# A change to a kernel

A Trainium2 kernel in raw Bass. Each change is traced through the code before it is run; then its result is given, and at the end why.

## The inputs

From the reference program:

~~~python
D_MODEL = 1024
BATCH = 1
SEQ = 256
DEPTH = 2
GRID_W = 64
CTX_LEN = 256
ROPE_THETA = 10000.0
NORM_EPS = 1e-6
SUBLN_EPS = 1e-5
LN_EPS = 1e-5
Q_BLOCK = 128
A_GROUPS = 8
A_WIDTH = D_MODEL // 2
A_GROUP_DIM = A_WIDTH // A_GROUPS
A_CHUNK = 128
B_HEADS = 4
B_HEAD_DIM = 64
B_V_DIM = 2 * B_HEAD_DIM
B_WIDTH = B_HEADS * B_V_DIM
B_QK = B_HEADS * 2 * B_HEAD_DIM
EVEN_IN = 3 * A_WIDTH + 2 * B_QK + 2 * B_WIDTH
EVEN_MIX = A_WIDTH + B_WIDTH
EVEN_SPLITS = (A_WIDTH, 2 * A_WIDTH, 3 * A_WIDTH, 3 * A_WIDTH + B_QK,
               3 * A_WIDTH + 2 * B_QK, 3 * A_WIDTH + 2 * B_QK + B_WIDTH)
C_HEADS = 8
C_NOPE = 128
C_ROPE = 64
C_V = 128
C_Q_RANK = 256
C_KV_RANK = 128
C_WIDTH = C_HEADS * C_V
ODD_IN = C_Q_RANK + C_KV_RANK + C_ROPE + C_WIDTH
ODD_SPLITS = (C_Q_RANK, C_Q_RANK + C_KV_RANK, C_Q_RANK + C_KV_RANK + C_ROPE)
N_EVEN = (DEPTH + 1) // 2
N_ODD = DEPTH // 2
F32 = jnp.float32
GLA_HEADS = 4
GLA_VW = D_MODEL // 2
GLA_DV = GLA_VW // GLA_HEADS
GLA_LORA = 16
def setup_inputs(seed=0):
    out = dict(first_inputs(seed))
    for name, value in second_inputs(seed + 1).items():
        if name != "x":
            out[name + "_2"] = value
    return out
def setup_inputs(seed=0):
    import zlib
    import numpy as np
    out = dict(_drawn_inputs(seed))
    spreads = {}
    factors = {'norm_w': 4.775,
     'ada_b': 3.534,
     'a_bs': 7.172,
     'a_ln_w': 7.886,
     'a_ln_b': 8.0,
     'b_lq1': 4.838,
     'b_lk1': 2.781,
     'b_lq2': 200.0,
     'b_lk2': 4.395,
     'b_subln_w': 6.906,
     'c_q_norm_w': 8.0,
     'c_kv_norm_w': 8.0,
     'gla_a_b_2': 4.827,
     'gla_norm_g_2': 4.761,
     'rwkv_w2_2': 8.0,
     'rwkv_a0_2': 3.099,
     'rwkv_k_k_2': 3.323,
     'rwkv_lnx_g_2': 2.803,
     'rwkv_lnx_b_2': 4.949}
    for name, (base, spread) in spreads.items():
        noise = np.random.default_rng([zlib.crc32(name.encode()), seed]).standard_normal(out[name].shape)
        drawn = base * np.exp(spread * noise) if base else spread * noise
        out[name] = __import__('jax').numpy.asarray(drawn.astype(out[name].dtype))
    for name, factor in factors.items():
        out[name] = (out[name] * factor).astype(out[name].dtype)
    return out
~~~

## The kernel

This version passes the check below. Parts that the changes do not touch are left out, as marked.

~~~python
import math
from contextlib import ExitStack, contextmanager
import numpy as np
import concourse.bass as bass
from concourse import mybir
F32 = mybir.dt.float32
F32R = mybir.dt.float32r
BF16 = mybir.dt.bfloat16
U32 = mybir.dt.uint32
ALU = mybir.AluOpType
ACT = mybir.ActivationFunctionType
AX_X = mybir.AxisListType.X
# ... lines 13 to 17 left out
SLOT = 2048
SLOTS = 4
WB = SLOT // KC
# ... lines 21 to 26 left out
C_H, C_N, C_R, C_V, C_Q, C_KV = 8, 128, 64, 128, 256, 128
# ... lines 28 to 49 left out
def constants():
# ... lines 51 to 64 left out
    parts["cosA"], parts["sinA"] = tiles(c), tiles(s)
# ... lines 66 to 123 left out
class Core:
    def __init__(self, nc, ctx, dram):
# ... lines 126 to 133 left out
        self.drained = {"act": self.sem("act_drained"), "dve": self.sem("dve_drained")}
# ... lines 135 to 197 left out
class Fills:
# ... lines 199 to 210 left out
    def wait_free(self, pe, n):
        if n >= BANKS:
            owner, count = self.count[n - BANKS]
            pe.wait_ge(self.k.drained[owner], count)
    def wait_drained(self, eng, n):
        owner, count = self.count[n]
        eng.wait_ge(self.k.drained[owner], count)
# ... lines 218 to 222 left out
    def drain(self, n, ins):
        ins.then_inc(self.k.drained[self.owners[n]], 1)
# ... lines 225 to 276 left out
def project(k, x, tokens, widths, outs, store, owner, low_on="pool", norm=None, loads=(), beside=None):
# ... lines 278 to 280 left out
    with nc.Block() as block:
        k.begin()
        split = Split(k, widths)
        counts, seen = [], dict(k.ndrained)
        for b in range(n):
            for i in range(len(outs(b))):
                seen[owner(b, i)] += 1
            counts.append(dict(seen))
        k.ndrained.update(seen)
        if beside:
            beside.begin(counts, loaded, 16 * len(loads))
        @block.tensor
        def _(pe):
            if norm:
                norm.tensor(pe)
            for b in range(n):
                if b >= 2:
                    for name in ("act", "dve"):
                        pe.wait_ge(k.drained[name], counts[b - 2][name])
# ... lines 300 to 321 left out
        def program(name, eng):
# ... lines 323 to 325 left out
            for b in range(-1, n):
# ... lines 327 to 333 left out
                if b >= 0 and name != "pool":
                    for i in range(len(outs(b))):
                        if owner(b, i) == name:
                            split.wait_done(eng, PARTS * b + PARTS - 1)
                            store(name, eng, b, i, k.bank[4 * (b % 2) + i]).then_inc(k.drained[name], 1)
# ... lines 339 to 360 left out
def plan_columns(k, w, c0, c1):
    for c in range(c0, c1, WB):
        n = min(WB, c1 - c)
        k.plan.append((w.rearrange("(k p) n -> p k n", p=P)[:, :, c:c + n], KC * n))
def setup(k):
# ... lines 366 to 370 left out
    with nc.Block() as block:
# ... lines 372 to 378 left out
        def _(act):
            o = CONST_AT["ident"][0]
            act.dma_start(k.ident[:, :], d["const"][:, o:o + P]).then_inc(loaded, 16)
            o = CONST_AT["ones"][0]
            act.dma_start(k.ones[:, :], d["const"][:, o:o + P]).then_inc(loaded, 16)
# ... lines 384 to 386 left out
def modulation(k, rms):
    nc = k.nc
    n = 24
    with k.room():
        cond = k.sb("silu_cond", [P, KC, 2])
        parts = k.sb("cond_parts", [P, KC, 4], F32R)
        rowed = k.sb("mod_rows", [4, n, WB])
        ready, turned = k.sem("cond_ready"), k.sem("mod_turned")
        with nc.Block() as block:
            k.begin()
            split = Split(k, [WB] * n)
# ... lines 398 to 409 left out
            def _(pe):
                pe.wait_ge(ready, 2)
                for b in range(n):
                    if 2 <= b < KC + 2:
                        rms.sum(pe, b - 2)
                    if b >= MOD_BANKS:
                        pe.wait_ge(k.drained["dve"], k.ndrained["dve"] + b - MOD_BANKS + 1)
                    for part in range(PARTS):
                        hi, lo = split.parts(pe, PARTS * b + part)
                        for c in range(KC // PARTS):
                            cc = KC // PARTS * part + c
                            pe.matmul(k.bank[b % MOD_BANKS][0:4, 0:WB], parts[:, cc, :], hi[:, c, :], start=(cc == 0), stop=False,
                                      skip_group_check=True)
                            mm = pe.matmul(k.bank[b % MOD_BANKS][0:2, 0:WB], parts[:, cc, 0:2], lo[:, c, :], start=False,
                                           stop=(cc == KC - 1), skip_group_check=True)
                        split.done(mm)
                for layer in range(2):
                    pe.wait_ge(k.drained["dve"], k.ndrained["dve"] + 12 * (layer + 1))
# ... lines 428 to 432 left out
            def _(dve):
# ... lines 434 to 436 left out
                for b in range(n + 1):
# ... lines 438 to 440 left out
                    if b >= 1:
# ... lines 442 to 444 left out
                        dve.tensor_copy(rowed[:, b - 1, :], k.bank[(b - 1) % MOD_BANKS][0:4, 0:WB]).then_inc(k.drained["dve"], 1)
# ... lines 446 to 536 left out
def project_out(k, src, tokens, update, name):
    per = 2 if tokens == T else 1
    outs = [("feature", [(0, P), (P, 2 * P)])] if per == 2 else [("feature", [(0, P)]), ("feature", [(P, 2 * P)])]
    project(k, src, tokens, [WB] * (D // WB), lambda b: outs,
# ... lines 541 to 587 left out
def rope_axial(eng, k, x, cos, sin, heads, tmp, S=None):
    S = S or k.pool
    xv = x.rearrange("p (h s e d) -> p (h s) e d", h=heads, s=2, e=2)
    tv = tmp.rearrange("p (h s e d) -> p (h s) e d", h=heads, s=2, e=2)
    x4 = x.rearrange("p (h s e d) -> p h s e d", h=heads, s=2, e=2)
    t4 = tmp.rearrange("p (h s e d) -> p h s e d", h=heads, s=2, e=2)
# ... lines 594 to 598 left out
    x3, t3 = x.rearrange("p (h d) -> p h d", h=heads), tmp.rearrange("p (h d) -> p h d", h=heads)
# ... lines 600 to 602 left out
def even_project(k, xn, proj, norm, beside, loads):
    kinds = ["gelu"] * 4 + ["silu"] * 2 + ["copy"] * 6 + ["silu"] * 2
    def store(name, eng, b, i, bank):
        func = {"gelu": ACT.Gelu, "silu": ACT.Silu, "copy": ACT.Copy}[kinds[b]]
        return copy(name, eng, proj[:, i, b * WB:b * WB + WB], bank[:, 0:WB], func)
    project(k, xn, TC, [WB] * 14, lambda b: [("token", m) for m in range(TC // P)], store,
            lambda b, i: "dve" if kinds[b] == "copy" else "act", norm=norm, beside=beside, loads=loads)
SPATIAL_AT = 7
class SpatialGating:
    def __init__(self, k, proj, wsT, row, const, mix, lam, rms):
        self.rms = rms
        self.k, self.proj, self.wsT, self.row, self.const, self.mix, self.lam = k, proj, wsT, row, const, mix, lam
        self.tmp = mix[:, 0, A_W:2 * A_W]
# ... lines 616 to 622 left out
    def begin(self, counts, loaded, n_loaded):
        self.counts, self.loaded, self.n_loaded = counts, loaded, n_loaded
    def half(self, m, s):
        return self.k.bank[4 * ((SPATIAL_AT + m) % 2) + s][:, WB:2 * WB].rearrange("p (g d) -> p g d", g=4)
# ... lines 627 to 643 left out
    def gpsimd(self, pool, b):
# ... lines 645 to 649 left out
        pool.wait_ge(k.drained["dve"], self.counts[9]["dve"])
        cos, sin = self.const("axcos")[:, m * B_D:m * B_D + B_D], self.const("axsin")[:, m * B_D:m * B_D + B_D]
        rope_axial(pool, k, self.proj[:, m, c0:c0 + 512], cos, sin, 2 * B_H, self.tmp)
        k.pool.settle(pool)
    def norm(self, dve, m):
        S, x = self.k.dve, self.vn[:, m % 2, :]
# ... lines 656 to 663 left out
        S, out = self.k.dve, self.mix[:, m, 0:A_W]
# ... lines 665 to 676 left out
    def vector(self, dve, b):
        k, S = self.k, self.k.dve
        if b == 4:
# ... lines 680 to 684 left out
            dve.wait_ge(k.drained["act"], self.counts[3]["act"])
# ... lines 686 to 697 left out
        if m == -1:
            self.norm(dve, 1)
            dve.wait_ge(k.drained["act"], self.counts[5]["act"])
# ... lines 701 to 928 left out
def odd_project(k, xn, cq, ckv, zT, norm):
# ... lines 930 to 938 left out
    project(k, xn, T, [WB, C_KV + C_R] + [WB] * 4, outs, store, lambda b, i: "dve" if b < 2 else "act", norm=norm)
def latent_norms(k, cq, ckv, row, const):
    nc = k.nc
    tmp = k.sb("odd_tmp", [P, C_Q])
    ss = k.sb("odd_ss", [P, 6])
    pooltmp = k.sb("krope_tmp", [P, C_R])
    with nc.Block() as block:
        k.begin()
        @block.gpsimd
        def _(pool):
            for m in range(4):
                kr = ckv[:, m, C_KV:C_KV + C_R]
                if m < 2:
                    rope_axial(pool, k, kr, const("axcos")[:, m * 64:m * 64 + 64], const("axsin")[:, m * 64:m * 64 + 64],
# ... lines 953 to 956 left out
        def _(dve):
            S = k.dve
            jobs = [(cq[:, m, :], "q_norm") for m in range(2)] + [(ckv[:, m, 0:C_KV], "kv_norm") for m in range(4)]
            for n, (x, w) in enumerate(jobs):
                width = x.shape[1]
                s = ss[:, n:n + 1]
                S.step(dve.tensor_tensor(tmp[:, 0:width], x, x, ALU.mult))
                S.settle(dve)
                S.step(dve.tensor_reduce(s, tmp[:, 0:width], AX_X, ALU.add))
# ... lines 966 to 1041 left out
def rotate_queries(k, qr, const):
    nc = k.nc
    tmp = k.sb("qrope_tmp", [P, 2, C_H * C_R])
    with nc.Block() as block:
        k.begin()
        def rotate(eng, S, m):
            rope_axial(eng, k, qr[:, m, :], const("axcos")[:, m * 64:m * 64 + 64], const("axsin")[:, m * 64:m * 64 + 64],
                       C_H, tmp[:, m, :], S)
# ... lines 1050 to 1071 left out
def first_block(k):
# ... lines 1073 to 1084 left out
    with k.room():
# ... lines 1086 to 1089 left out
        const = lambda name: consts[:, 0:128] if name == "axcos" else consts[:, 128:256]
        o = CONST_AT["axcos"][0]
        loads = [(rows[:, :], d["rows"].partition_broadcast(P)), (consts[:, :], d["const"][:, o:o + 256]), (wsT[:, :, :], d["a_wsT"])]
        nlam = k.sb("nlam", [P, 1])
        k.mod = k.sb("mod", [P, 2, 24, 2])
        with k.room():
# ... lines 1096 to 1098 left out
            with k.room():
                proj = k.sb("proj", [P, 4, 7 * A_W])
                with k.room():
                    xn = k.sb("xn_hi", [P, KC, TC], F32R), k.sb("xn_lo", [P, KC, TC], F32R)
                    rms.out = xn
                    even_project(k, xn, proj, rms, SpatialGating(k, proj, wsT, row, const, mix, nlam[:, :], rms), loads)
# ... lines 1105 to 1118 left out
        with k.room():
# ... lines 1120 to 1125 left out
            with k.room():
                latent_norms(k, cq, ckv, row, const)
# ... lines 1128 to 1138 left out
            with k.room():
                rotate_queries(k, qr, const)
# ... lines 1141 to 1201 left out
        k, S = self.k, self.k.dve
# ... lines 1203 to 1223 left out
def recurrent_project(k, b, loads):
# ... lines 1225 to 1234 left out
    def store(kind, eng, blk, i, bank):
        if blk < 2:
            return copy(kind, eng, b[("gq", "gk")[blk]], bank[:, :].rearrange("p (a t) -> p a t", a=2))
        if blk < 6:
            name = "gv" if blk < 4 else "gg"
            return copy(kind, eng, b[name][:, i, (blk % 2) * WB:(blk % 2) * WB + WB], bank[:, 0:WB], ACT.Silu if blk >= 4 else ACT.Copy)
# ... lines 1241 to 1247 left out
def recurrent_prepare(k, b, const):
# ... lines 1249 to 1267 left out
    with nc.Block() as block:
# ... lines 1269 to 1333 left out
        def _(dve):
# ... lines 1335 to 1357 left out
            for f in range(2):
                ins = dve.tensor_tensor_scan(b["gla"][:, f, :], const("within"), b["gla"][:, f, :], 0.0, ALU.mult, ALU.add)
# ... lines 1360 to 1375 left out
            for f in range(4):
                ins = dve.tensor_tensor_scan(b["cum"][:, f, :], const("within"), b["la"][:, f, :], 0.0, ALU.mult, ALU.add)
# ... lines 1378 to 1609 left out
                S.step(dve.tensor_tensor(b["S"][:, :, :], b["S"][:, :, :], spread(b["gdec"][:, :, last], 2, P), ALU.mult))
                S.settle(dve)
                dve.wait_ge(s3, 2 * c + 1)
                dve.tensor_tensor(b["S"][:, :, :], b["S"][:, :, :], k.bank[5][:, 0:2 * P].rearrange("p (f e) -> p f e", f=2),
                                  ALU.add).then_inc(s3_out, 1)
# ... lines 1615 to 1691 left out
def recurrent_layer(k):
    d = k.d
    c = lambda name: d["const"][:, CONST_AT[name][0]:CONST_AT[name][0] + CONST_AT[name][1]]
# ... lines 1695 to 1700 left out
    with k.room():
# ... lines 1702 to 1706 left out
        const = lambda name: cpart[:, P + 2:P + 2 + T]
# ... lines 1708 to 1712 left out
        with k.room():
# ... lines 1714 to 1722 left out
            with k.room():
# ... lines 1724 to 1741 left out
                with k.room():
                    recurrent_prepare(k, b, const)
# ... lines 1744 to 1763 left out
            load(k, "rows2", [(rows, d["rows"][n0:n1].partition_broadcast(P))])
            with k.room():
                recurrent_finish(k, b, row, mix)
        mixT = k.sb("mixT2_hi", [P, KC, T], F32R), k.sb("mixT2_lo", [P, KC, T], F32R)
        jobs = [([mix[:, m, 512 * g + P * f:512 * g + P * f + P] for f in range(4)],
                 tuple(x[:, 4 * g:4 * g + 4, m * P:m * P + P] for x in mixT)) for g in range(2) for m in range(2)]
        to_feature_major(k, jobs, "recurrent_mix", True)
        project_out(k, mixT, T, to_residual(k), "recurrent")
DSA_BLOCKS = [I_D + I_H] + [WB] * 2 + [2 * S_D] + [WB] * 4
def sparse_project(k, b, norm, loads, beside):
    def store(name, eng, blk, m, bank):
        if blk == 0:
            dst = b["kw"][:, m, 0:I_D + I_H]
        elif blk < 3:
            dst = b["qi"][:, m, (blk - 1) * WB:(blk - 1) * WB + WB]
        elif blk == 3:
            dst = b["kv"][:, m, :]
        else:
            dst = b["q"][:, m, (blk - 4) * WB:(blk - 4) * WB + WB]
        return copy(name, eng, dst, bank[:, 0:DSA_BLOCKS[blk]])
    project(k, (k.xh, k.xl), T, DSA_BLOCKS, lambda blk: [("token", 0), ("token", 1)], store,
            lambda blk, m: "dve" if blk < 4 else "act", norm=norm, loads=loads, beside=beside)
def rotate_halves(eng, S, x, heads, cos, sin, tmp, done):
    half = cos.shape[1]
    x3 = x.rearrange("p (g e) -> p g e", e=half)
    t3 = tmp[:, 0:heads * 2 * half].rearrange("p (g e) -> p g e", e=half)
    x4 = x.rearrange("p (h s e) -> p h s e", s=2, e=half)
    t4 = tmp[:, 0:heads * 2 * half].rearrange("p (h s e) -> p h s e", s=2, e=half)
    S.step(eng.tensor_tensor(t3, x3, spread(sin, 1, 2 * heads), ALU.mult))
    S.settle(eng)
    S.step(eng.tensor_tensor(x3, x3, spread(cos, 1, 2 * heads), ALU.mult))
    S.settle(eng)
    eng.tensor_tensor(x4[:, :, 0, :], x4[:, :, 0, :], t4[:, :, 1, :], ALU.subtract).then_inc(done, 1)
    eng.tensor_tensor(x4[:, :, 1, :], x4[:, :, 1, :], t4[:, :, 0, :], ALU.add).then_inc(done, 1)
class KeySelection:
    def __init__(self, k, b, const, norm, work):
        self.k, self.b, self.const, self.norm = k, b, const, norm
        flat = work.rearrange("p c t -> p (c t)")
        self.relu = flat[:, 0:8 * T].rearrange("p (n m t) -> p n m t", n=4, m=2)
        self.tmp, self.tmp_pool = work[:, KC, :], work[:, KC + 1, :]
        self.best = k.sb("best8", [P, 2, 8])
        self.rotated, self.turned, self.turned_out, self.scored, self.rectified, self.used, self.q_pool, self.q_dve, self.q_turned = (
            k.sem(n) for n in ("index_rotated", "index_turned", "index_turned_out", "index_scored", "rectified", "relu_used",
                               "q_rotated_pool", "q_rotated_dve", "q_turned"))
    def begin(self, counts, loaded, n_loaded):
        self.counts, self.loaded, self.n_loaded = counts, loaded, n_loaded
    def bank(self, n):
        return self.k.bank[(2, 6, 3, 7)[n % 4]]
    def turn(self, pe, bank, tiles):
        for i, x in enumerate(tiles):
            mm = pe.transpose(bank[:, i * P:i * P + P], x, self.k.ident[:, :])
        mm.then_inc(self.turned, 1)
    def score(self, pe, h):
        b = self.b
        r = slice(64 * (h % 2), 64 * (h % 2) + 64)
        for m in range(2):
            mm = pe.matmul(self.bank(h)[:, m * T:m * T + T], b["qiT"][r, h // 2, m * P:m * P + P], b["ki2T"][r, :], start=True, stop=True)
        mm.then_inc(self.scored, 1)
    def tensor(self, pe, blk):
        b = self.b
        qi = lambda f: [b["qi"][:, m, P * (f + i):P * (f + i) + P] for i in range(2) for m in range(2)]
        if blk == 3:
            pe.wait_ge(self.rotated, 8)
            self.turn(pe, self.bank(0), qi(0))
            self.turn(pe, self.bank(1), [b["ki2"][:, m, :] for m in range(2)])
        if blk == 4:
            pe.wait_ge(self.rotated, 16)
            self.turn(pe, self.bank(2), qi(2))
            self.turn(pe, self.bank(3), [b["kv"][:, m, 0:S_D] for m in range(2)])
            pe.wait_ge(self.turned_out, 2)
            self.score(pe, 0)
            self.score(pe, 1)
            pe.wait_ge(self.turned_out, 3)
            self.score(pe, 2)
            pe.wait_ge(self.turned_out, 4)
            self.score(pe, 3)
        if blk == 5:
            for h in range(4, I_H):
                pe.wait_ge(self.rectified, h - 3)
                self.score(pe, h)
# ... lines 1844 to 1850 stand in the diff
                mm.then_inc(self.q_turned, 1)
    def turn_out(self, act, n, dst, cols):
        act.wait_ge(self.turned, n + 1)
        src = self.bank(n)[:, 0:cols]
        if len(dst.shape) == 3:
            src = src.rearrange("p (f t) -> p f t", f=dst.shape[1])
        act.activation(dst, src, ACT.Copy).then_inc(self.turned_out, 1)
    def rectify(self, act, h):
        act.wait_ge(self.scored, h + 1)
        if h >= 4:
            act.wait_ge(self.used, 2 * (h - 3))
        act.activation(self.relu[:, h % 4, :, :], self.bank(h)[:, :].rearrange("p (m t) -> p m t", m=2), ACT.Relu).then_inc(self.rectified, 1)
    def scalar(self, act, blk):
        b = self.b
        if blk == 2:
            self.turn_out(act, 0, b["qiT"][:, 0:2, :], 2 * T)
            self.turn_out(act, 1, b["ki2T"][:, :], T)
        if blk == 3:
            self.turn_out(act, 2, b["qiT"][:, 2:4, :], 2 * T)
            self.turn_out(act, 3, b["kT"][:, :], T)
            act.wait_ge(self.norm.ready, KC)
            for h in range(4):
                self.rectify(act, h)
        if blk == 4:
            for h in range(4, I_H):
                self.rectify(act, h)
        if blk == 7:
            for j in range(4):
# ... lines 1879 to 1890 stand in the diff
                    pool.wait_ge(self.q_pool, 4 * j + 2 * m)
                rotate_halves(pool, self.k.pool, b["q"][:, m, j * WB:j * WB + WB], 2, const("cosA", m), const("sinA", m), self.tmp_pool, self.q_pool)
    def accumulate(self, dve, h):
        score = self.b["score"]
        for m in range(2):
            n = 2 * h + m
            dve.wait_ge(self.rectified, h + 1)
            r, w = self.relu[:, h % 4, m, :], self.b["wi"][:, m, h:h + 1]
            if h == 0:
                dve.tensor_scalar(score[:, m, :], r, w, None, ALU.mult).then_inc(self.used, 1)
            else:
                dve.wait_ge(self.used, n - 1)
                dve.scalar_tensor_tensor(out=score[:, m, :], in0=r, scalar=w, in1=score[:, m, :],
                                         op0=ALU.mult, op1=ALU.add).then_inc(self.used, 1)
    def choose(self, dve):
        S, const, best = self.k.dve, self.const, self.best
        score, bias = self.b["score"], self.b["bias"]
        dve.wait_ge(self.used, 2 * I_H)
        S.step(dve.tensor_tensor(score[:, :, :], score[:, :, :], const("causal"), ALU.mult))
        S.settle(dve)
        S.step(dve.tensor_tensor(score[:, :, :], score[:, :, :], const("notcausal"), ALU.add))
        S.settle(dve)
        for _ in range(TOPK // 8):
            for m in range(2):
                S.step(dve.max(best[:, m, :], score[:, m, 0:P * (m + 1)]))
            S.settle(dve)
            for m in range(2):
                x = score[:, m, 0:P * (m + 1)]
                S.step(dve.match_replace(x, best[:, m, :], x, GONE))
            S.settle(dve)
        S.step(dve.tensor_scalar(bias[:, :, :], score[:, :, :], 10 * NEG, None, ALU.is_lt))
        S.settle(dve)
        S.step(dve.tensor_tensor(bias[:, :, :], bias[:, :, :], const("causal"), ALU.mult))
        S.settle(dve)
        S.step(dve.tensor_scalar(bias[:, :, :], bias[:, :, :], -1.0, -NEG, ALU.add, ALU.mult))
    def vector(self, dve, blk):
        k, b, const, S = self.k, self.b, self.const, self.k.dve
        if blk < 4:
            dve.wait_ge(k.drained["dve"], self.counts[blk]["dve"])
        if blk == 0:
            dve.wait_ge(self.loaded, self.n_loaded)
            for m in range(2):
                x = b["kw"][:, m, 0:I_D]
                rotate_halves(dve, S, x, 1, const("cosI", m), const("sinI", m), self.tmp, self.q_dve)
                dve.wait_ge(self.q_dve, 2 * m + 2)
                for c in range(2):
                    dve.tensor_copy(b["ki2"][:, m, c * I_D:c * I_D + I_D], x).then_inc(self.rotated, 1)
                S.step(dve.tensor_scalar(b["wi"][:, m, :], b["kw"][:, m, I_D:I_D + I_H], I_H ** -0.5 * I_D ** -0.5, None, ALU.mult))
        if blk in (1, 2):
            for m in range(2):
                dve.wait_ge(self.rotated, 4 * blk + 2 * m)
                rotate_halves(dve, S, b["qi"][:, m, (blk - 1) * WB:(blk - 1) * WB + WB], 4, const("cosI", m), const("sinI", m), self.tmp, self.rotated)
        if blk == 3:
            for m in range(2):
                dve.wait_ge(self.rotated, 12 + 2 * m)
                rotate_halves(dve, S, b["kv"][:, m, 0:S_D], 1, const("cosA", m), const("sinA", m), self.tmp, self.rotated)
            S.settle(dve)
            for h in range(4):
                self.accumulate(dve, h)
        if blk == 4:
            for h in range(4, I_H):
# ... lines 1952 to 1961 stand in the diff
        b = {}
        mixT = k.sb("mixT3_hi", [P, S_H, T], F32R), k.sb("mixT3_lo", [P, S_H, T], F32R)
        with k.room():
            n0 = CONST_AT["cosA"][0]
            n1 = CONST_AT["notcausal"][0] + CONST_AT["notcausal"][1]
            cs = k.sb("consts3", [P, n1 - n0])
            def const(name, m=None):
                o, n = CONST_AT[name]
                if m is None:
                    return cs[:, o - n0:o - n0 + n].rearrange("p (m t) -> p m t", m=2)
                return cs[:, o - n0 + m * (n // 2):o - n0 + (m + 1) * (n // 2)]
            for name, shape in (("q", [P, 2, D]), ("kv", [P, 2, 2 * S_D]), ("qi", [P, 2, 512]), ("kw", [P, 2, I_D + I_H]),
                                ("ki2", [P, 2, 2 * I_D]), ("wi", [P, 2, I_H]), ("qT", [P, S_H, T]), ("kT", [P, T]),
                                ("qiT", [P, 4, T]), ("ki2T", [P, T]), ("score", [P, 2, T]), ("bias", [P, 2, T])):
                b[name] = k.sb("s_" + name, shape)
            with k.room():
                work = k.sb("ln_work", [P, KC + 2, T])
                norm = LayerNorm(k, ("ffn_g", 0), ("ffn_b", 0), "ffn0", work)
                sparse_project(k, b, norm, [(cs[:, :], d["const"][:, n0:n1])], KeySelection(k, b, const, norm, work))
            def scores_of(pe, unit, out):
                m, h = unit
                return pe.matmul(out, b["qT"][:, h, m * P:m * P + P], b["kT"][:, :], start=True, stop=True)
            def store(dve, u, bank):
                m, h = u
                t = slice(m * P, m * P + P)
                k.dve.step(dve.tensor_copy(mixT[0][:, h, t], bank))
                k.dve.settle(dve)
                return dve.tensor_tensor(mixT[1][:, h, t], bank, mixT[0][:, h, t].bitcast(F32), ALU.subtract)
            with k.room():
                attention(k, [(m, h) for m in range(2) for h in range(S_H)], T, scores_of,
                          lambda u, c: b["kv"][:, c, S_D:2 * S_D], S_D ** -0.5, lambda u: b["bias"][:, u[0], :], store, "sparse")
        project_out(k, mixT, T, to_residual(k), "sparse")
PAIR = 2
STREAM = P_N // PAIR
ROUND = SLOTS
ROUNDS = STREAM // ROUND // 2
STEPS = ROUND * PAIR
POOL_ROUNDS = 5
HALF_J = P_N // 2
GROUP = 4
SMALL = 21 * T
QUART = PART // P
def peer_source(k, layer, side, j):
    if side == "u":
        return k.d["peer_uT"][layer, bass.ds(j, PAIR)].rearrange("j p k i -> p j (k i)")
    return k.d["peer_v_2"][layer].rearrange("(i j) d -> i j d", j=P_N)[:, bass.ds(j, PAIR), :]
def peer_queries(k, qT, norm, loads):
    project(k, (k.xh, k.xl), T, [WB] * 4, lambda b: [("feature", [(0, P), (P, 2 * P)])],
            lambda name, eng, b, i, bank: copy(name, eng, qT[:, 2 * b:2 * b + 2, :], bank[:, :].rearrange("p (h t) -> p h t", h=2)),
            lambda b, i: "dve", norm=norm, loads=loads)
class Peer:
    def __init__(self, k, layer, hidden, qT, keys, iota):
        self.k, self.layer, self.hidden, self.qT, self.keys = k, layer, hidden, qT, keys
        self.o = HALF_J * T
        self.s = self.scratch(2 * 16 * P_N).rearrange("p (m i n) -> p m i n", m=2, i=16)
        self.v16 = self.scratch(512).rearrange("p (m i n) -> p m i n", m=2, i=16)
        self.i16 = self.scratch(512).bitcast(U32).rearrange("p (m i n) -> p m i n", m=2, i=16)
        self.i16f = self.scratch(512).rearrange("p (m i n) -> p m i n", m=2, i=16)
        self.cand = self.scratch(2 * P_H * 256).rearrange("p (m i n) -> p m i n", m=2, i=P_H)
        self.best = self.scratch(256).rearrange("p (m i n) -> p m i n", m=2, i=P_H)
        self.pos = self.scratch(256).bitcast(U32).rearrange("p (m i n) -> p m i n", m=2, i=P_H)
        self.half = self.scratch(512).bitcast(U32).rearrange("p (m s n) -> p m s n", m=2, s=2)
        self.halff = self.scratch(512).rearrange("p (m s n) -> p m s n", m=2, s=2)
        self.pick = self.scratch(P * 16).rearrange("p (i n) -> p i n", n=16)
        self.sums = self.scratch(16).rearrange("p (m n) -> p m n", m=2)
        self.row_of, self.col_of = (self.scratch(256).rearrange("p (m n) -> p m n", m=2) for _ in range(2))
        self.gate = self.scratch(256).rearrange("p (m i n) -> p m i n", m=2, i=P_H)
        self.rest = self.scratch(2 * T).rearrange("p (t c) -> p t c", c=2)
        self.iota = iota
        self.iota1 = k.sb("iota1", [P, P], BF16)
        at = 0
        def small(*shape):
            nonlocal at
            n = int(np.prod(shape))
            at += n
            return k.small[:, at - n:at]
        fold = lambda view, names, **sizes: view.rearrange("p (" + names + ") -> p " + names, **sizes)
        self.left = fold(small(2, GROUP, P), "g t i", g=2, t=GROUP)
        self.right = fold(small(2, GROUP, 3, HALF_J), "g t q j", g=2, t=GROUP, q=3)
        self.hot = fold(small(GROUP, HALF_J), "t j", t=GROUP)
# ... lines 2042 to 2210 left out
        k, S = self.k, self.k.dve
# ... lines 2212 to 2256 left out
        S, gate = self.k.dve, self.gate
# ... lines 2258 to 2264 left out
        k, S = self.k, self.k.dve
# ... lines 2266 to 2381 left out
def peer_layer(k, layer):
    nc, d = k.nc, k.d
    c = lambda name: d["const"][:, CONST_AT[name][0]:CONST_AT[name][0] + CONST_AT[name][1]]
# ... lines 2385 to 2484 left out
def lay_out(inputs):
# ... lines 2486 to 2508 left out
    a["const"], a["mask"] = CONST, MASK
# ... lines 2510 to 2520 left out
~~~

## The check

Each version is built for the chip and then run in the instruction-level simulator with its race detector on. The run must end, and the outputs must be finite and agree with the reference within bounds. A version can fail by a data race, a semaphore race, a deadlock, NaN or inf, wrong values, a read of memory that it has not written, or a refusal by the build. The simulator fills memory that was never written with NaN and refuses most reads of bytes that still belong to an earlier tile.

## Change 1, to the kernel above

~~~diff
--- before.py
+++ after.py
@@ -1844,7 +1844,7 @@
         if blk == 8:
             for j in range(4):
                 pe.wait_ge(self.rectified, 5 + j)
-                pe.wait_ge(*((self.q_pool, 4 * j + 4) if j < 3 else (self.q_dve, 8)))
+                pe.wait_ge(*((self.q_pool, 4 * j + 4) if j < 2 else (self.q_dve, 4 * j)))
                 for i in range(4):
                     f, m = 2 * j + i // 2, i % 2
                     mm = pe.transpose(self.bank(j)[:, i * P:i * P + P], b["q"][:, m, f * P:f * P + P], self.k.ident[:, :])
@@ -1879,12 +1879,12 @@
                 act.wait_ge(self.q_turned, j + 1)
                 self.k.act.step(act.activation(b["qT"][:, 2 * j:2 * j + 2, :], self.bank(j)[:, :].rearrange("p (f t) -> p f t", f=2), ACT.Copy))
     def gpsimd(self, pool, blk):
-        if blk not in (6, 7):
+        if blk != 6:
             return
         b, const = self.b, self.const
         pool.wait_ge(self.loaded, self.n_loaded)
         pool.wait_ge(self.norm.ready, KC)
-        for j in ((0, 1), (2,))[blk - 6]:
+        for j in range(2):
             pool.wait_ge(self.k.drained["act"], self.counts[4 + j]["act"])
             for m in range(2):
                 if j or m:
@@ -1952,10 +1952,10 @@
                 self.accumulate(dve, h)
             self.choose(dve)
         if blk == 7:
-            dve.wait_ge(k.drained["act"], self.counts[7]["act"])
-            for m in range(2):
-                dve.wait_ge(self.q_dve, 4 + 2 * m)
-                rotate_halves(dve, S, b["q"][:, m, 3 * WB:4 * WB], 2, const("cosA", m), const("sinA", m), self.tmp, self.q_dve)
+            for j, m in ((2, 0), (2, 1), (3, 0), (3, 1)):
+                dve.wait_ge(k.drained["act"], self.counts[4 + j]["act"])
+                dve.wait_ge(self.q_dve, 4 * j - 4 + 2 * m)
+                rotate_halves(dve, S, b["q"][:, m, j * WB:j * WB + WB], 2, const("cosA", m), const("sinA", m), self.tmp, self.q_dve)
 def sparse_layer(k):
     d = k.d
     with k.room():
~~~

### Trace

1. The diff, in order.
   - `KeySelection.tensor`, `blk == 8`: the wait before the transposes of group j now uses `q_pool >= 4j+4` for j = 0, 1 and `q_dve >= 4j` for j = 2, 3. It touches banks 2, 6, 3, 7 and `b["q"]`.
   - `gpsimd`: the early return now fires for every blk but 6.
   - `gpsimd`: the loop is `range(2)` instead of `((0, 1), (2,))[blk - 6]`. It touches `q_pool`, `tmp_pool` and columns of `b["q"]`.
   - `vector`, `blk == 7`: four rotations (2,0), (2,1), (3,0), (3,1) instead of two. Each waits on `drained["act"]` and on `q_dve >= 4j-4+2m`. It touches `self.tmp`, `q_dve` and `b["q"]` columns `j*WB` to `j*WB+WB`.

2. Count of `q_pool`. `rotate_halves` gives two increments per call: `eng.tensor_tensor(x4[:, :, 0, :], ...).then_inc(done, 1)` and its twin on half 1. In blk 6 the pool runs (0,0) with no wait, ending at 2. (0,1) waits 4·0+2·1 = 2 and ends at 4, (1,0) waits 4 and ends at 6, and (1,1) waits 6 and ends at 8. PE asks for 4 at j = 0 and 8 at j = 1, so both are reached. No printed wait asks for 12 any more. The old j = 2 wait on 12 went with its producer.

3. Count of `q_dve`. Blk 0 calls `rotate_halves(..., self.tmp, self.q_dve)` for m = 0, 1, each followed by `dve.wait_ge(self.q_dve, 2 * m + 2)`, so the count is 4 and has been seen by the Vector queue. In blk 7:
   - (2,0) waits 8-4+0 = 4 and ends at 6.
   - (2,1) waits 6 and ends at 8.
   - (3,0) waits 12-4 = 8 and ends at 10.
   - (3,1) waits 10 and ends at 12.

   Blks 1, 2 and 3 use `self.rotated` as `done`, so they add nothing here. PE waits 8 for j = 2 and 12 for j = 3. Both are reached and neither exceeds the total of 12.

4. Can PE's wait on 8 be met by increments of group 3 while a half of (2,1) is outstanding? Increments 9 and 10 come from (3,0), which sits behind `dve.wait_ge(self.q_dve, 8)`. At that point all eight earlier increments must have landed, so 8 means both halves of (2,0) and (2,1). The wait on 12 needs every increment. The pool side has the same shape: increments 5 and 6 are behind the wait on 4. Only one engine raises each semaphore. No ambiguous wait results.

5. Do the rotated columns match the transposes? `f, m = 2 * j + i // 2, i % 2` with column `f * P`. At j = 2, f is 4 or 5, columns 512 to 767, both m. The Vector call at j = 2 covers `2*WB` to `3*WB`. WB is 256, since `sparse_project` stores four blocks of WB into D = 1024, so that is 512 to 767. At j = 3 both sides are 768 to 1023. Groups 0 and 1 (0 to 511) remain with the pool. Every column is rotated exactly once.

6. Is the data in `b["q"]` there when the Vector engine reads group 2? Group j is written by `store` at blk 4+j, owned by act (`"dve" if blk < 4 else "act"`). The wait is `counts[4 + j]["act"]`, so counts[6] for j = 2 and counts[7] for j = 3. This is weaker than the old single wait on counts[7] for the first pair, but it names exactly the block that wrote it. ScalarE may still be storing block 7 into columns 768 to 1023 while group 2 is rotated at 512 to 767. The bytes are disjoint. Each store raises the count on its own completion through `.then_inc(k.drained[name], 1)`, and the ScalarE queue is strict FIFO according to the Trainium skill's PSUM page, so block 7's increments do not stand in for block 6's.

7. Scratch on the Vector side. `self.tmp` is `work[:, KC, :]`, T = 256 wide. `rotate_halves` uses `heads * 2 * half` columns. Two heads filling 256 columns of x gives half = 64 and 256 columns of tmp. It fits, and this is the shape group 3 already had.
   - Between calls: the next call's first write of tmp overwrites what both final operations of the previous one read. The wait on `4j-4+2m` covers both of those operations, across the j = 2 to j = 3 boundary as well (8).
   - Before (2,0): is blk 3's last use of tmp finished? Its last two operations raise `rotated` to 20 or to 16? Blk 0 gives 4 copies. Blks 1 and 2 give 4 each, reaching 12, and blk 3 gives 4, reaching 16. PE's `pe.wait_ge(self.rotated, 16)` precedes score 0, hence `scored`, `rectified`, and the Vector wait in `accumulate(dve, 0)`. Those reads are therefore complete before blk 7.

8. Could the Vector and Pool engines now meet in memory? Pool uses `work[:, KC + 1, :]` and columns 0 to 511. Vector uses `work[:, KC, :]` and columns 512 to 1023. Both only read `const("cosA", m)` and `const("sinA", m)`. The Vector queue waited for `self.loaded` in blk 0, and the pool keeps its own wait on `loaded` and `norm.ready`. The moved work has passed these gates: the Vector queue also went through `rectified`, which follows `act.wait_ge(self.norm.ready, KC)`. Sharing the SBUF port can block an engine, but the Trainium skill's SBUF page treats that as a stall, so it costs time only.

9. Same-engine hazards inside the new calls. The first operation reads x and writes tmp, then `S.settle(eng)`. The second writes x in place, then settles. The two final ones write disjoint halves of x and read tmp. (2,1) touches another m plane and (3,0) other columns, so only tmp is shared, closed in step 7. `choose` ends with an unsettled `S.step` on `bias`, while (2,0) touches neither bias nor score. All SBUF inputs start at partition 0, so the pair of tensor inputs shares a quadrant.

10. Is there a cycle? The Vector engine in blk 7 waits for ScalarE's stores of blocks 6 and 7. ScalarE's `scalar(blk == 7)` waits for `q_turned`, which PE raises to 4 only after those rotations. A cycle would need that wait queued ahead of block 7's stores. The exact position of the beside call in `program` is in left-out lines, but the previous Vector body already waited on counts[7] and PE's last transpose on its result. The same edge was present with the same blk numbers. The new edge is PE's j = 2 waiting on the Vector engine instead of the Pool. Its requirement, block 6 drained, is weaker than what j = 3 needs. Vector's blk 7 waits on nothing from Pool's rotations or from PE's blk 8. The Pool in blk 6 waits for blocks 4 and 5 only, the same as the old `(0, 1)` entry. No edge points back.

11. PSUM. The transposes still go to banks 2, 6, 3, 7 behind `rectified >= 5 + j`. Project stores read banks `4 * (b % 2) + i` with i in 0, 1, so 0, 1, 4, 5. Nothing there changed. ScalarE reads bank(j) after `q_turned >= j + 1`, also unchanged.

12. Weighing. The riskiest new access is PE's transpose of group 2 against the Vector engine's in-place rotation of it, and it is closed by `(self.q_dve, 4 * j)` with increments 9 and 10 held behind the wait on 8. The reuse of `self.tmp` is closed by `dve.wait_ge(self.q_dve, 4 * j - 4 + 2 * m)`. The arithmetic per element is the same on another engine, and the Vector page describes it as fp32 internally. The forecast is that the version runs to the end with matching values. The remaining doubt lies in the left-out body of `program`.

Verdict before the run: it passes the check (chance of passing: 95 in 100).

### Result

The version passed the check. It also gave the right result on a Trainium2 chip.

## Why change 1 passed

A near version deadlocked:

~~~text
DeadlockException: Deadlock detected!
simulate(): machine quiescent with 15 timeline(s) still parked — deadlock:
  The program has branches, so an instruction said to be still to come may never run.
  Core 0: PE is stuck at I-15764 (Matmult, kernel.py:1850): q_rotated_pool (Sem213) is 8 and must be >= 12. Everything found on this core that adds to it has run; PL I-16336 (TensorTensor, kernel.py:1797) is the last in program order.
[cut]
~~~

From that version to this one:

~~~diff
--- before.py
+++ after.py
@@ -1845,5 +1845,5 @@
             for j in range(4):
                 pe.wait_ge(self.rectified, 5 + j)
-                pe.wait_ge(*((self.q_pool, 4 * j + 4) if j < 3 else (self.q_dve, 8)))
+                pe.wait_ge(*((self.q_pool, 4 * j + 4) if j < 2 else (self.q_dve, 4 * j)))
                 for i in range(4):
                     f, m = 2 * j + i // 2, i % 2
~~~

Two engines now share the rotation of `b["q"]`, so the PE must wait on the semaphore of whichever engine rotated each group. That is where it could break. `for j in range(2)` in `gpsimd` makes four calls of `rotate_halves`, two increments each, so `q_pool` ends at 8. `q_dve` starts blk 7 at 4 and reaches 8 after group 2 and 12 after group 3. The line `(self.q_pool, 4 * j + 4) if j < 2 else (self.q_dve, 4 * j)` asks for 4, 8, 8 and 12, each the exact end of its group.

The near version keeps `if j < 3 else (self.q_dve, 8)`. At j = 2 that asks `q_pool` for 12. The message shows it: `q_rotated_pool (Sem213) is 8 and must be >= 12`, PE stuck at I-15764, everything that adds to it already run, the last being Pool's I-16336. The rule comes from the code and the message: a wait cannot exceed what its remaining producers add.

The old j = 3 wait on 8 would also be too low there, since 8 now marks the end of group 2. The deadlock hides this, so its effect is not run.

The Vector calls stay ordered on the shared `self.tmp` by `dve.wait_ge(self.q_dve, 4 * j - 4 + 2 * m)`, which asks for 4, 6, 8, 10.

The trace in hindsight. The forecast was right. Steps 2 and 3 decided it: `q_pool` ends at 8 with no wait above 8, and `q_dve` runs 4, 6, 8, 10, 12 against PE waits of 8 and 12. Step 4 closes the early-release risk by placing increments 9 and 10 behind the wait on 8, and step 7 closes the scratch reuse, with `rotated` recounted as 4, 8, 12, 16. Step 10 rested partly on the left-out body of `program`; the result settles that no cycle forms there. The chip run gave the right result as well, which the simulator pass alone would not show.

To carry over. When work guarded by counting semaphores moves from one engine to another, recount every wait on both semaphores: the old one's total falls, and the new one's thresholds must mark the end of each group, for the groups that did not move as well.
